# A change to a kernel

A Trainium2 kernel in raw Bass. Each change is traced through the code before it is run; then its result is given, and at the end why.

## The inputs

From the reference program:

~~~python
D_MODEL = 1024
BATCH = 1
SEQ = 512
DEPTH = 2
N_MIXERS = 2
N_LRU_LAYERS = (DEPTH + 1) // 2
N_FOX_LAYERS = DEPTH // 2
EPS = 1e-6
LRU_WIDTH = 1536
LRU_BLOCKS = 12
LRU_BLOCK_W = LRU_WIDTH // LRU_BLOCKS
CONV_WIDTH = 4
LRU_C = 8.0
FOX_HEADS = 16
FOX_HEAD_DIM = 64
FOX_WIDTH = FOX_HEADS * FOX_HEAD_DIM
Q_BLOCK = 128
NEG_INF = -1e30
D_CONV = D_MODEL
CONV_WIDTH_2 = 3
RET_HEADS = 4
RET_QK_DIM = 128
RET_V_DIM = 256
RET_QK = RET_HEADS * RET_QK_DIM
RET_V = RET_HEADS * RET_V_DIM
CHUNK = 128
ROPE_BASE = 10000.0
D_FF = 4 * D_MODEL
MAX_START = 1024
IN_SIZES = (D_CONV, D_CONV, D_CONV, RET_QK, RET_QK, RET_V, RET_V, D_MODEL, D_MODEL)
D_IN = 3 * D_CONV + 2 * RET_QK + 2 * RET_V + 2 * D_MODEL
_drawn_inputs = setup_inputs
def setup_inputs(seed=0):
    out = dict(first_inputs(seed))
    for name, value in second_inputs(seed + 1).items():
        if name != "x":
            out[name + "_2"] = value
    return out
def setup_inputs(seed=0):
    import zlib
    import numpy as np
    out = dict(_drawn_inputs(seed))
    spreads = {}
    factors = {'lru_ba': 8.0,
     'lru_bx': 8.0,
     'ret_norm_2': 7.135,
     'norm_final_2': 8.05,
     'norm_mlp_2': 3.457}
    for name, (base, spread) in spreads.items():
        noise = np.random.default_rng([zlib.crc32(name.encode()), seed]).standard_normal(out[name].shape)
        drawn = base * np.exp(spread * noise) if base else spread * noise
        out[name] = __import__('jax').numpy.asarray(drawn.astype(out[name].dtype))
    for name, factor in factors.items():
        out[name] = (out[name] * factor).astype(out[name].dtype)
    return out
~~~

## The kernel

This version passes the check below. Parts that the changes do not touch are left out, as marked.

~~~python
import math
from contextlib import ExitStack
import numpy as np
import concourse.bass as bass
from concourse import mybir
from concourse.alu_op_type import AluOpType as ALU
F32 = mybir.dt.float32
F32R = mybir.dt.float32r
BF16 = mybir.dt.bfloat16
I32 = mybir.dt.int32
ACT = mybir.ActivationFunctionType
AX_X = mybir.AxisListType.X
P = 128
SEQ = 512
D = 1024
DT = D // P
TT = SEQ // P
EPS = 1e-6
LRU_W = 1536
LT = LRU_W // P
# ... lines 21 to 23 left out
HD = 64
CONV2 = 3
# ... lines 26 to 32 left out
CB, CC, CU, CQ, CK, CV, CG, CGA, CGB = (int(v) for v in np.cumsum(
    [0, D, D, D, RH * RQK, RH * RQK, RH * RV, RH * RV, D]))
KT = 2
CW = KT * 512
# ... lines 37 to 40 left out
V_NG = 0
V_FG = V_NG + 2 * DT
# ... lines 43 to 47 left out
V_BF = V_AP + LT
V_LAYER = V_BF + 1
L_MIX, L_MLP, L_CW, L_RN = 0, DT, 2 * DT, 2 * DT + CONV2 * DT
L_COLS = L_RN + DT
V_NF = V_LAYER + LAYERS * L_COLS
V_COLS = V_NF + DT
# ... lines 54 to 71 left out
def two_pi_parts():
    parts, rest = [], 2 * math.pi
# ... lines 74 to 79 left out
    def __init__(self, kind, chunks=0, turns=0, incs=None, **args):
        self.kind, self.chunks, self.turns, self.args = kind, chunks, turns, args
        self.incs = incs or {}
class Bind:
    def __init__(self, name, value, body):
        self.name, self.value, self.body = name, value, body
SPLIT = {"a_hi": 4, "a_lo": 4}
INCS = {
# ... lines 88 to 115 left out
    "cu": {"vec": 4},
    "cb": {"vec": 16, **SPLIT},
    "ga": {"act_out": 4},
    "merge": {"vec": 4, **SPLIT},
    "up": {"act_out": 4, **SPLIT},
# ... lines 121 to 126 stand in the diff
    def s(kind, chunks=0, turns=0, stats=False, **args):
        incs = dict(INCS[kind])
        if stats:
            for k, v in STATS.items():
                incs[k] = incs.get(k, 0) + v
            if kind in TOKEN_COLUMNS:
                incs["vec"] += TT
        if "at" in args:
            incs = {"vec": 2, "a_hi": 2, "a_lo": 2}
        if "exps" in args:
            incs["act_out"] = incs.get("act_out", 0) + 4
        if args.get("apart"):
            incs = {"act_out": DT // 2, "vec": 2}
        if kind == "fox_gate" and args["part"] == "open":
            incs = {}
        if kind == "v" and args["to"] == "ret":
            incs = {"a_hi": TT}
        if args.get("rescale"):
# ... lines 145 to 155 stand in the diff
    def open_and_close(kind, *between, chunks=4, stats=False, **args):
        n = chunks // 2
        opening = s(kind, n, 0, part="open", **args)
        opening.incs = {}
        return [opening, *between, s(kind, n, 1, stats, part="close", **args)]
    def last_product(chunks, k, gain, **args):
        first, second = norm(gain)
# ... lines 163 to 165 left out
        at = {"b": n // 2, "half": n % 2}
# ... lines 167 to 180 left out
    for n, step in enumerate(lru):
# ... lines 182 to 192 left out
    def up():
# ... lines 194 to 200 left out
    v, g_, gb, turn = s("v", 4, 1, to="ret"), s("g", 4, 1), s("gb", 4, 1), s("ret_turn", 0, 1)
    def retention(**args):
# ... lines 203 to 211 stand in the diff
    def last_quarter(*work):
        return Bind("quarter", QUARTERS - 1, [*up(), *work])
    first = Bind("layer", 0, [*retention(rescale=True), *rest(),
                              last_quarter(*last_product(4, "y", "next", scaled=True))])
    last = Bind("layer", 1, [*retention(), *rest(),
# ... lines 217 to 220 left out
    for step, after in zip(working, working[1:]):
# ... lines 222 to 231 left out
class Chunks:
    def __init__(self, items):
# ... lines 234 to 245 left out
        for chunks, seven in steps + [(AHEAD, False)]:
# ... lines 247 to 251 left out
            first, done = len(self.raw_slot), len(self.operand)
# ... lines 253 to 273 left out
class Tally:
    def __init__(self):
        self.fixed = {k: 0 for k in COUNTED}
# ... lines 277 to 280 left out
    def value(self, name, plus=0, times=1):
        return times * self.fixed[name] + plus
    def var(self, name):
        return next(v for n, v in reversed(self.loops) if n == name)
    def walk(self, items, emit):
        for item in items:
            if isinstance(item, Step):
                before = dict(self.fixed)
# ... lines 289 to 296 left out
def build(nc, stream, xT, vecs, consts, positions, outT):
# ... lines 298 to 306 left out
    with ctx:
# ... lines 308 to 311 left out
        x = sb("x", [P, DT, SEQ], F32)
        h_both = sb("h_both", [P, 2, DT, SEQ], F32R)
# ... lines 314 to 319 stand in the diff
        w_lo = sb("w_lo", [P, RING, CW], F32R)
        arena_at = nc.sbuf_base
        arena = sb("arena", [P, A_WORDS], F32)
        rms = sb("rms", [P, SEQ], F32)
        rms_col = sb("rms_col", [P, TT], F32)
        sumsq = sb("sumsq", [P, SEQ], F32)
        vec_t = sb("vec_t", [P, V_COLS], F32)
# ... lines 327 to 337 left out
        bank = [ctx.enter_context(nc.psum_tensor(f"bank{i}", [P, SEQ], F32)) for i in range(8)]
        def area(at, *shape):
            n = int(np.prod(shape))
            assert at + n <= A_WORDS
            v = arena[:, at:at + n]
            if len(shape) == 2:
                v = v.rearrange("p (a b) -> p a b", a=shape[0])
            return v
        xc = area(0, LT, SEQ)
        u_pad = area(LT * SEQ, 4, SEQ + CONV1 - 1)
        at = LT * SEQ + 4 * (SEQ + CONV1 - 1)
# ... lines 349 to 354 left out
        def halves(row):
            return row.rearrange("p (a b) -> p a b", a=2)
# ... lines 357 to 380 left out
        z_pad = area(8192, 4, SEQ + CONV2 - 1)
        tmp2 = area(8192 + 4 * (SEQ + CONV2 - 1), 2, SEQ)
        decay = area(A_TAIL, RH, SEQ)
        cos_t, sin_t = area(A_TAIL + RH * SEQ, SEQ), area(A_TAIL + RH * SEQ + SEQ, SEQ)
        up_t = area(0, 4, SEQ)
# ... lines 386 to 394 stand in the diff
        raw_sum = area(10752, SEQ)
        fold_h, fold_sq, fold_eps = small[:, 0:DT], small[:, DT:2 * DT], small[:, 2 * DT:2 * DT + 1]
        fox_t = area(6144, 4, SEQ)
# ... lines 398 to 431 left out
        hi_ready = sem("hi_ready")
        lo_ready = sem("lo_ready")
        chunk_used = sem("chunk_used")
        bank_ready = sem("bank_ready")
        evacuated = sem("evacuated")
        a_hi = sem("a_hi")
        a_lo = sem("a_lo")
        act_out = sem("act_out")
        vec = sem("vec")
# ... lines 441 to 450 left out
        summed = sem("summed")
        mixed_hi = sem("mixed_hi")
        mixed_lo = sem("mixed_lo")
# ... lines 454 to 509 left out
        def _(pe):
# ... lines 511 to 532 left out
            def product(step, tile, ready=None, tokens_out=False):
                part = step.args.get("part")
                set_ = 4 * (T.fixed["turn"] % 2)
                k_at = KT * step.args.get("done", step.chunks if part == "close" else 0)
                for c in range(step.chunks):
# ... lines 538 to 554 left out
                    for kt in range(KT):
# ... lines 556 to 563 left out
                        first = k == 0
                        last = part != "open" and c == step.chunks - 1 and kt == KT - 1
                        for n in range(4):
# ... lines 567 to 585 left out
                            if last:
                                mm.then_inc(bank_ready, 1)
                    if c < step.chunks - 1 or part == "open":
                        mm.then_inc(chunk_used, 1)
# ... lines 590 to 592 left out
            def seven_products(step):
                set_ = begin_turn()
                sevens.add(T.fixed["turn"])
                first, lent, sum_, last = (bank[set_ + n] for n in range(4))
                early_t, late_t = slice(0, SEQ // 2), slice(SEQ // 2, SEQ)
# ... lines 598 to 604 stand in the diff
                        (sum_, of_quarter(1, late_t), False, 4, None))
                for place, (to, tile, fresh, seeds, mix) in enumerate(plan):
                    slot = (T.fixed["chunk"] + place) % RING
                    pe.wait_ge(lo_ready, T.value("chunk", place + 1))
                    if mix is not None:
                        pe.wait_ge(mixed_lo, T.mark["mix"] + mix + 1)
                    if seeds:
                        pe.wait_ge(seeded, T.value("seeds", seeds))
# ... lines 613 to 623 left out
                    if place < len(plan) - 1:
                        mm.then_inc(chunk_used, 1)
                    else:
                        mm.then_inc(bank_ready, 4)
            def mix(step):
                T.mark["mix"] = T.value("mixes")
            def up(step):
# ... lines 631 to 769 left out
                def value(pair, j):
                    for hh in (2 * pair, 2 * pair + 1):
                        rows = slice(HD * (hh % 2), HD * (hh % 2) + HD)
                        mm = pe.matmul(bank[7][rows, P * j:SEQ], v_tok[:, j, hh * HD:hh * HD + HD],
                                       probs_t(hh, j), start=j == 0, stop=j == TT - 1)
                    return mm
# ... lines 776 to 842 left out
            def whole_norm(step):
                pe.wait_ge(evacuated, T.value("turn", -4, 4))
                sums, spread = norm_banks(T)
# ... lines 846 to 857 left out
            def nothing(step):
                pass
# ... lines 860 to 863 left out
            kinds = {"prep": prep, "norm": norm, "x": of_h, "gates": gates, "lru_gate": of_h,
                     "residual": of_y, "forget": forget, "fq": of_h, "fk": of_h, "v": of_h,
                     "first_head": attention, "attention": attention, "last_turn": attention,
                     "last_head": attention, "fox_gate": fox_gate, "fold": nothing, "trig": nothing,
# ... lines 868 to 874 stand in the diff
            for n in range(AHEAD + bool(step.args.get("led")), AHEAD + step.chunks):
                yield n, (T.fixed["chunk"] + n) % RING
        def up_pair(n, t):
            return up_t[:, n:n + 2, t].rearrange("p n (a b) -> p n a b", a=2)
        def bank_pair(row):
            return row.rearrange("p (n b a) -> p n a b", n=2, a=2)
        def raw_of(T, n):
            place, raw, group = chunks.operand[T.fixed["chunk"] + n]
# ... lines 883 to 890 left out
        def _(act):
# ... lines 892 to 897 left out
            def round_raw(raw, made, slot, w):
# ... lines 899 to 902 left out
                A.activation(w_hi[:, slot, w], w_raw[:, chunks.raw_slot[raw], w], ACT.Copy).then_inc(hi_ready, 1)
            def split_ahead(step):
# ... lines 905 to 907 left out
                for n, slot in [next_slot(T)] if runs_ahead(step) else split_slots(T, step):
                    if n == RING - 1 and not opened:
                        wait(act, bank_ready, T.value("turn", 0, 4))
                    else:
                        act.wait_ge(chunk_used, T.value("used", n - RING + 1))
                    round_ahead(n, slot)
            owed = []
# ... lines 915 to 927 stand in the diff
                def ahead(n):
# ... lines 929 to 966 stand in the diff
                        act.wait_ge(vec, made + n + 1)
                        hi(n, up_t[:, n, :], slot + n)
                def first_squares():
                    for n in range(2):
                        act.wait_ge(evacuated, done)
                        A.activation(up_t[:, n, :], up_t[:, n, :], ACT.Square).then_inc(act_out, 1)
                def first_highs():
                    for n in range(2):
                        act.wait_ge(act_out, outs + n + 1)
                        hi(n, up_t[:, n, :], slot + n)
# ... lines 977 to 999 stand in the diff
                    return
                if T.fixed["turn"] > 0:
                    wait(act, evacuated, T.value("turn", -4 if late else 0, 4))
                for s, name in ((vec, "vec"), (a_lo, "a_lo"), (act_out, "act_out"), (a_hi, "a_hi")):
                    wait(act, s, T.value(name, -4 if step.kind == "conv" and name == "act_out" else 0))
            def banks(n, plus=0):
                act.wait_ge(bank_ready, T.value("turn", 4 * plus + n + 1, 4))
# ... lines 1007 to 1015 left out
            def hi(n, src, slot):
                A.activation(y_hi[:, slot, :], src, ACT.Copy).then_inc(a_hi, 1)
            def prep(step):
                act.dma_start(vec_t[:, :], vecs).then_inc(vecs_in, 16)
                act.wait_ge(consts_ready, MEMSETS)
                A.activation(small[:, 79:80], eps_t[:, :], ACT.Copy)
                act.wait_ge(vecs_in, 16)
            def rates(step):
                act.wait_ge(consts_ready, CONSTS)
# ... lines 1025 to 1030 stand in the diff
                return vec_t[:, g + k:g + k + 1]
            def norm(step):
# ... lines 1033 to 1035 left out
                if step.args["part"] == 1 and not isinstance(step.args["gain"], int):
# ... lines 1037 to 1039 left out
                    for i in range(DT // 2):
                        k = DT // 2 + i
                        A.activation(h_hi[:, k, :], x[:, k, :], ACT.Copy, scale=gain_column(step, k))\
                            .then_inc(a_hi, 1)
                    return
                for i in range(DT // 2):
                    k = step.args["part"] * DT // 2 + i
                    added(i)
                    A.activation(h_hi[:, k, :], x[:, k, :], ACT.Copy, scale=gain_column(step, k))\
                        .then_inc(a_hi, 1)
# ... lines 1050 to 1079 left out
            def added(i):
# ... lines 1081 to 1246 left out
            def g_step(step):
                in_place(lambda n: sg[:, n, :], ACT.Silu)
            def gb_step(step):
                half = T.var("half")
                in_place(lambda n: m_t[:, half * 4 + n, :], ACT.Sigmoid)
            def ret_proj(step):
# ... lines 1253 to 1272 left out
            def up(step):
                set_ = 4 * (T.fixed["turn"] % 2)
                for n in range(4):
                    banks(n)
                    A.activation(halves(up_t[:, n, :]), in_order(bank[set_ + n][:, :]), ACT.Relu).then_inc(evacuated, 1)
                read, outs, slot = T.value("turn", 0, 4), T.value("act_out"), 4 * step.args["j"]
                def squares_of_all():
                    for n in PART_ORDER:
                        act.wait_ge(evacuated, read + n + 1)
                        A.activation(up_t[:, n, :], up_t[:, n, :], ACT.Square).then_inc(act_out, 1)
                def highs_of_all():
# ... lines 1284 to 1290 stand in the diff
                set_ = 4 * (T.fixed["turn"] % 2)
                to, done = (v_tok, evacuated) if step.args["to"] == "fox" else (rv_hi, a_hi)
                for t in range(TT):
                    banks(t)
                    A.activation(to[:, t, :], bank[set_ + t][:, :], ACT.Copy, scale=rms_col[:, t:t + 1])\
                        .then_inc(done, 1)
# ... lines 1297 to 1325 left out
        def _(dve):
# ... lines 1327 to 1331 left out
            def remainder(n, slot):
                place, first, group = chunks.operand[T.fixed["chunk"] + n]
# ... lines 1334 to 1341 left out
                src = raw[{B21: 3, T3: 1, B22: 2}.get(place, 0)]
# ... lines 1343 to 1361 left out
            def banks(n, plus=0):
                dve.wait_ge(bank_ready, T.value("turn", 4 * plus + n + 1, 4))
            def got(n):
                dve.wait_ge(vec, T.value("vec", n))
            def read(n):
                dve.wait_ge(evacuated, T.value("turn", n + 1, 4))
            def acted(n):
                dve.wait_ge(act_out, T.value("act_out", n))
            def the_bank(n):
                return bank[4 * (T.fixed["turn"] % 2) + n]
            def product_bank(n):
                return in_order(the_bank(n)[:, :])
            def evacuate(tile):
                for n in range(4):
                    banks(n)
                    V.tensor_tensor(halves(tile(n)), product_bank(n), halves(rms[:, :]), ALU.mult).then_inc(evacuated, 1)
# ... lines 1378 to 1428 left out
            def rates(step):
# ... lines 1430 to 1451 left out
                link(V.scalar_tensor_tensor(out=c3, in0=c2, scalar=2.0, in1=c3, op0=ALU.mult, op1=ALU.add))
                link(V.tensor_scalar(rate[:, :], c3, LRU_C / 2, None, ALU.mult))
# ... lines 1454 to 1459 stand in the diff
                return vec_t[:, g + k:g + k + 1]
            def lo_of_h(k, i, gain):
                dve.wait_ge(a_hi, T.value("a_hi", i + 1))
                V.scalar_tensor_tensor(out=h_lo[:, k, :], in0=x[:, k, :], scalar=gain,
                                       in1=h_hi[:, k, :].bitcast(F32), op0=ALU.mult,
                                       op1=ALU.subtract).then_inc(a_lo, 1)
            def add_square(k, square, last):
                acted(square)
                if k == 0:
                    V.tensor_copy(sumsq[:, :], xsq[:, 0, :]).then_inc(vec, 1)
# ... lines 1470 to 1788 left out
            def ret_out(step):
                both = [(t, hh) for t in range(TT) for hh in range(2)]
# ... lines 1791 to 1795 left out
                diff, mean, var = small[:, 48:56], small[:, 56:64], small[:, 64:72]
# ... lines 1797 to 1827 left out
            def g_step(step):
                evacuate(lambda n: sg[:, n, :])
            def gb_step(step):
# ... lines 1831 to 1835 left out
            def ret_proj(step):
                half = T.var("half")
                for n in range(4):
                    banks(n)
                    m = halves(m_t[:, half * 4 + n, :])
                    V.tensor_tensor(m, product_bank(n), m, ALU.mult).then_inc(evacuated, 1)
                if step.args.get("rescale"):
# ... lines 1843 to 1864 stand in the diff
                    vb = 8 * pair
                    if pair:
                        dve.wait_ge(a_lo, T.value("a_lo", 2))
                    for tap in range(CONV2):
                        for q in range(2):
# ... lines 1870 to 1873 left out
                            if tap == 0:
                                V.tensor_scalar(tmp2[:, q, :], z, col, None, ALU.mult).then_inc(vec, 1)
# ... lines 1876 to 1879 left out
                    for q in range(2):
# ... lines 1881 to 1884 left out
                        V.tensor_tensor(z, product_bank(n), z, ALU.mult).then_inc(evacuated, 1)
                    for q in range(2):
                        read(2 * pair + q)
                        V.tensor_tensor(tmp2[:, q, :], tmp2[:, q, :], rms[:, :], ALU.mult).then_inc(vec, 1)
                    for q in range(2):
                        n = 2 * pair + q
                        dve.wait_ge(a_hi, T.value("a_hi", n + 1))
                        V.tensor_tensor(y_lo[:, half * 4 + n, :], tmp2[:, q, :],
                                        y_hi[:, half * 4 + n, :].bitcast(F32), ALU.subtract).then_inc(a_lo, 1)
            def merge(step):
                j = step.args["j"]
                for n in range(4):
                    banks(n)
                    g = halves(ga_t[:, 4 * j + n, :])
                    V.tensor_tensor(g, product_bank(n), g, ALU.mult).then_inc(evacuated, 1)
                for n in range(4):
                    read(n)
# ... lines 1902 to 1964 stand in the diff
                                           op0=ALU.max, op1=ALU.mult).then_inc(vec, 1)
                def last_lows():
# ... lines 1967 to 1971 left out
                if step.args["paired"]:
                    ahead(10)
                    owed.extend((last_lows, first_lows))
                else:
# ... lines 1976 to 1985 stand in the diff
                    for i, n in enumerate(PART_ORDER):
# ... lines 1987 to 1993 stand in the diff
                     "residual": residual, "forget": forget, "log_sig": log_sig, "cumulate": cumulate, "fq": fq_step,
                     "fk": fk_step,
                     "first_head": attention, "attention": attention, "last_turn": attention,
                     "last_head": attention, "fox_gate": fox_gate, "fold": fold, "trig": trig,
# ... lines 1998 to 2004 stand in the diff
                    seven(step)
                    return
                closing = step.args.get("part") == "close" and step.kind in ("x", "lru_gate", "residual")
# ... lines 2008 to 2017 left out
def order_of_weights(lru_w_in, lru_wa, lru_wx, lru_w_out, fox_w_in, fox_w_out, w_in, w_conv_out,
                     w_ret_out, w_o, w_up, w_down):
    def group(w, columns, rows=None):
        w = w[rows] if rows is not None else w
        cols = np.concatenate([w[:, a:a + n] for a, n in columns], axis=1)
        return cols.reshape(-1, KT, P, 512).transpose(0, 2, 1, 3).reshape(-1, P, CW)
    def stored_by_halves(chunks):
        return chunks.reshape(-1, P, KT, 256, 2).transpose(0, 1, 2, 4, 3).reshape(-1, P, CW)
    def quarters(w):
        w = w.reshape(2, DT // 2, P, 2, 2 * P)
        return np.stack([w[k, :, :, n].transpose(1, 0, 2).reshape(P, CW) for k, n in ((0, 0), (0, 1), (1, 1), (1, 0))])
    out = []
    for step, args in flat(schedule()):
        kind = step.kind
        b = args.get("b", 0)
        half = args.get("half", 0)
        layer = args.get("layer", 0)
# ... lines 2035 to 2040 left out
        elif kind == "gates":
            blocks = slice(4 * b + 2 * half, 4 * b + 2 * half + 2)
            both = np.concatenate([lru_wa[blocks], lru_wx[blocks]])
# ... lines 2044 to 2062 left out
        elif kind in ("fq", "fk", "fox_gate") or (kind == "v" and "layer" not in args):
            at = {"fq": 0, "fk": D, "v": 2 * D, "fox_gate": 3 * D}[kind]
            out.append(group(fox_w_in, [(at + 512 * half, 512)], rows))
            if kind == "v":
                out[-1] = stored_by_halves(out[-1])
# ... lines 2068 to 2075 stand in the diff
            out.append(group(w_ret_out[layer], [(512 * half, 512)]))
        elif kind == "merge":
            out.append(group(w_conv_out[layer], [(512 * j, 512)]))
        elif kind == "up":
# ... lines 2080 to 2085 left out
    half = RQK // 2
# ... lines 2087 to 2125 left out
    args = [nc.dram_tensor(f"in_{k}", v.shape, mybir.dt.from_np(v.dtype), kind="ExternalInput").ap()
            for k, v in arrays.items()]
# ... lines 2128 to 2131 left out
~~~

## The check

Each version is built for the chip and then run in the instruction-level simulator with its race detector on. The run must end, and the outputs must be finite and agree with the reference within bounds. A version can fail by a data race, a semaphore race, a deadlock, NaN or inf, wrong values, a read of memory that it has not written, or a refusal by the build. The simulator fills memory that was never written with NaN and refuses most reads of bytes that still belong to an earlier tile.

## Change 1, to the kernel above

~~~diff
--- before.py
+++ after.py
@@ -121,6 +121,7 @@
     "mix": {"act_out": DT // 2, "sums": 12, "mixes": 2},
     "final": {"act_out": 1, "vec": 1},
 }
+SEVEN_INCS = {"up": {"vec": 4, "act_out": 2}, "cc": {"vec": 3}, "cu": {"vec": 8}}
 STATS = {"stats": 1, "sumsq_read": 1, "vec": 1}
 TOKEN_COLUMNS = ("forget", "qk")
 def schedule():
@@ -145,11 +146,13 @@
             incs["vec"] = incs.get("vec", 0) + 1 + DT
         if args.get("seven"):
             chunks = len(SEVEN)
-            incs = {**incs, "vec": 4, "act_out": 2, "seeds": 4}
+            incs = {**incs, **SEVEN_INCS[kind], "seeds": 4}
         if args.get("scaled"):
             incs["vec"] = incs.get("vec", 0) + 4
+        if kind == "mix" and args.get("rest"):
+            incs = {**incs, "sums": 16, "vec": 2}
         if args.get("mixing"):
-            incs = {**incs, "sums": 4, "mixes": 2}
+            incs = {**incs, "sums": 4 if kind == "up" else 0, "mixes": 2}
         return Step(kind, chunks, turns, incs, stats=stats, **args)
     def norm(gain):
         return [s("norm", gain=gain, part=0), s("norm", gain=gain, part=1)]
@@ -203,9 +206,12 @@
         return [s("enter"), Bind("half", 0, [s("qk", 4, 1, True), v, *scores, g_, *outs]),
                 Bind("half", 1, [v]), Bind("half", 0, [turn]), Bind("half", 1, [s("qk", 4, 1), g_, *scores]),
                 Bind("half", 0, [gb]), Bind("half", 1, [*outs, gb, turn]),
-                Bind("half", 0, [s("ret_proj", 4, 1, **args)]), Bind("half", 1, [s("ret_proj", 4, 1)])]
+                Bind("half", 0, [s("mix", rest=True), s("ret_proj", 4, 1, led=True, **args)]), Bind("half", 1, [s("ret_proj", 4, 1)])]
     def rest():
-        return [*(Bind("half", n, [s("cc", 4, 1), s("cu", 4, 1), s("cb", 4, 1), s("ga", 4, 1)]) for n in range(2)),
+        def both(**args):
+            return [s("cc", 0, 1, seven=True, **args), s("cu", 0, 1, seven=True)]
+        return [Bind("half", 0, [*both(mixing=True), s("ga", 4, 1), s("cb", 4, 1)]),
+                Bind("half", 1, [*both(), s("cb", 4, 1), s("ga", 4, 1)]),
                 s("merge", 4, 1, j=0), s("merge", 4, 1, j=1), *last_product(4, "m", "mlp"),
                 Bind("quarter", 0, [*first_up(), *down(True)]),
                 *(Bind("quarter", n, [*up(), *down()]) for n in range(1, QUARTERS - 1))]
@@ -314,6 +320,7 @@
         h_hi, h_lo = h_both[:, 0], h_both[:, 1]
         y_hi_at = nc.sbuf_base
         y_hi = sb("y_hi", [P, LT, SEQ], F32R)
+        y_lo_at = nc.sbuf_base
         y_lo = sb("y_lo", [P, LT, SEQ], F32R)
         w_raw = sb("w_raw", [P, RING, CW], F32)
         w_hi = sb("w_hi", [P, RING, CW], F32R)
@@ -386,9 +393,32 @@
         mixed_raw = area(MIX_AT + 4 * CW, 4, CW)
         mixed = nc.alloc_sbuf_tensor_at("mixed", [P, 2, 4, DT // 2, SEQ // 2], F32R, offset=arena_at + 4 * MIX_AT)
         early = area(MIX_AT + 8 * CW, DT // 2, SEQ // 2)
+        y_lo_raw = nc.alloc_sbuf_tensor_at("y_lo_raw", [P, LT * SEQ], F32, offset=y_lo_at)
+        def in_rest(step):
+            return step.args.get("rest") or step.kind in ("cc", "cu")
+        def mixed_at(n):
+            return {0: 8, 1: 10, 2: 4, 3: 6}[n]
+        def mixed_part(step, part, n):
+            if not in_rest(step):
+                return mixed[:, part, n]
+            return (y_hi, y_lo)[part][:, mixed_at(n):mixed_at(n) + 2, :].rearrange("p a (c t) -> p (a c) t", c=2)
+        def mixed_sum(step, n):
+            if not in_rest(step):
+                return mixed_raw[:, n, :]
+            if n < 2:
+                return y_lo_raw[:, mixed_at(n) * SEQ:(mixed_at(n) + 2) * SEQ]
+            return area(8192 if n == 2 else 5120, CW)
+        def early_of(step):
+            return area(4096, DT // 2, SEQ // 2) if in_rest(step) else early
+        kept_rest = area(6144, 4, SEQ)
+        squared_rms = sumsq[:, :]
+        def z_pair(n, t):
+            return z_pad[:, n:n + 2, CONV2 - 1 + t.start:CONV2 - 1 + t.stop].rearrange("p n (a b) -> p n a b", a=2)
+        def tmp_pair(q):
+            return tmp2[:, q, :].rearrange("p (n a b) -> p n a b", n=2, a=2)
         kept_t = nc.alloc_sbuf_tensor_at("kept_t", [P, 4, SEQ], F32, offset=y_hi_at + 4 * DT * SEQ)
-        def kept(T, n):
-            return kept_t[:, 2 * (T.fixed["turn"] % 2) + n, :]
+        def kept(T, step, n):
+            return (kept_rest if in_rest(step) else kept_t)[:, 2 * (T.fixed["turn"] % 2) + n, :]
         xsq = area(0, 2, SEQ)
         raw_sq = area(8704, 2, SEQ)
         last_sq = area(0, DT // 2, SEQ)
@@ -598,7 +628,7 @@
                 def of_quarter(k_half, t):
                     return lambda part, k: h_both[:, part, 4 * k_half + k, t]
                 def of_mixed(n):
-                    return lambda part, k: mixed[:, part, n, k, :]
+                    return lambda part, k: mixed_part(step, part, n)[:, k, :]
                 plan = ((first, of_quarter(0, early_t), True, 0, None), (lent, of_mixed(0), True, 0, 0),
                         (sum_, of_mixed(1), False, 1, 1), (first, of_quarter(1, early_t), False, 1, None),
                         (sum_, of_mixed(2), False, 3, 2), (last, of_mixed(3), False, 3, 3),
@@ -868,7 +898,7 @@
                      "log_sig": nothing, "cumulate": nothing, "rates": nothing, "enter": enter, "gate_mul": gate_mul, "conv": conv,
                      "taps": nothing, "input_gate": nothing, "scan": nothing, "squares": nothing,
                      "qk": of_h, "ret_scores": ret_scores, "ret_out": ret_out, "ret_turn": ret_turn,
-                     "g": of_h, "gb": of_h, "ret_proj": of_y, "cc": of_h, "cu": of_h, "cb": of_h,
+                     "g": of_h, "gb": of_h, "ret_proj": of_y, "cc": seven_products, "cu": seven_products, "cb": of_h,
                      "ga": of_h, "merge": of_y, "up": up, "mix": mix, "final": whole_norm}
             T.walk(steps, lambda step: kinds[step.kind](step))
         def split_slots(T, step):
@@ -915,13 +945,11 @@
             def pay(count=None):
                 for _ in range(len(owed) if count is None else min(count, len(owed))):
                     owed.pop(0)()
-            def nothing():
-                pass
             def seven(step):
                 part_before[0] = None
                 set_ = 4 * (T.fixed["turn"] % 2)
                 first, lent, sum_, last = (bank[set_ + n][:, :] for n in range(4))
-                slot = 4 * step.args["j"]
+                slot = 4 * step.args.get("j", 0)
                 before, done = T.value("turn", 0, 4), T.value("turn", 4, 4)
                 def products(n):
                     act.wait_ge(chunk_used, T.value("used", n))
@@ -929,38 +957,69 @@
                     round_ahead(n, (T.fixed["chunk"] + n) % RING)
                 def keep(out, src):
                     A.activation(out, src, ACT.Copy).then_inc(seeded, 1)
-                def positive(src, t):
-                    return A.activation(up_pair(0, t), bank_pair(src), ACT.Relu)
+                def mixed_highs():
+                    for n in (2, 3):
+                        mixed_high(step, n, T.value("sums", step.incs["sums"]))
+                def tiles_out(src, t):
+                    if step.kind == "up":
+                        return A.activation(up_pair(0, t), bank_pair(src), ACT.Relu)
+                    return A.activation(z_pair(0, t), bank_pair(src), ACT.Copy)
+                def first_out():
+                    if step.kind == "cu":
+                        return
+                    act.wait_ge(a_lo, T.value("a_lo"))
+                    act.wait_ge(evacuated, before)
+                    if step.kind == "cc":
+                        act.wait_ge(vec, T.value("vec"))
+                    tiles_out(first, slice(0, SEQ // 2)).then_inc(evacuated, 1)
                 if not step.args.get("led"):
                     act.wait_ge(bank_ready, before)
                     ahead(3)
                 products(1)
                 keep(sum_, first)
-                pay(2)
-                ahead(4)
-                products(2)
-                keep(kept(T, 0), lent)
-                pay(1)
-                if step.args.get("mixing"):
-                    mixed_high(2, T.value("sums", 4))
-                    mixed_high(3, T.value("sums"))
-                products(3)
-                keep(last, sum_)
-                ahead(5)
-                pay(1)
-                ahead(6)
-                products(4)
-                act.wait_ge(a_lo, T.value("a_lo"))
-                act.wait_ge(evacuated, before)
-                positive(first, slice(0, SEQ // 2)).then_inc(evacuated, 1)
-                ahead(7)
-                products(5)
-                keep(kept(T, 1), sum_)
+                if step.kind == "up" and step.args.get("mixing"):
+                    ahead(4)
+                    products(2)
+                    keep(kept(T, step, 0), lent)
+                    mixed_highs()
+                    products(3)
+                    keep(last, sum_)
+                    ahead(5)
+                    pay(1)
+                    ahead(6)
+                    products(4)
+                    ahead(7)
+                    products(5)
+                    keep(kept(T, step, 1), sum_)
+                    pay(1)
+                    first_out()
+                else:
+                    pay(2)
+                    ahead(4)
+                    products(2)
+                    keep(kept(T, step, 0), lent)
+                    pay(1)
+                    if step.args.get("mixing"):
+                        mixed_highs()
+                    products(3)
+                    keep(last, sum_)
+                    ahead(5)
+                    pay(1)
+                    ahead(6)
+                    products(4)
+                    if not step.args.get("mixing"):
+                        first_out()
+                    ahead(7)
+                    products(5)
+                    keep(kept(T, step, 1), sum_)
+                    if step.args.get("mixing"):
+                        first_out()
                 ahead(8)
                 products(6)
                 ahead(9)
                 act.wait_ge(bank_ready, done)
-                positive(sum_, slice(SEQ // 2, SEQ)).then_inc(evacuated, 3)
+                if step.kind != "cu":
+                    tiles_out(sum_, slice(SEQ // 2, SEQ)).then_inc(evacuated, 3)
                 outs, made, next_slot_ = T.value("act_out"), T.value("vec"), (T.fixed["chunk"] + 10) % RING
                 def last_highs():
                     for n in (2, 3):
@@ -977,23 +1036,24 @@
                 raw, combined_at = raw_of(T, 10)
                 def next_chunk():
                     round_raw(raw, combined_at, next_slot_, slice(0, CW))
+                rest = (last_highs, first_squares, first_highs) if step.kind == "up" else ()
                 if step.args["paired"]:
-                    owed.extend((next_chunk, last_highs, first_squares, first_highs))
+                    owed.extend((next_chunk, *rest))
                 else:
-                    last_highs()
-                    next_chunk()
-                    first_squares()
-                    first_highs()
-            def mixed_high(n, sums):
+                    for part in (*rest[:1], next_chunk, *rest[1:]):
+                        part()
+            def mixed_high(step, n, sums):
                 act.wait_ge(summed, sums)
-                A.activation(mixed[:, 0, n], mixed_raw[:, n, :].rearrange("p (a b) -> p a b", a=DT // 2),
+                A.activation(mixed_part(step, 0, n), mixed_sum(step, n).rearrange("p (a b) -> p a b", a=DT // 2),
                              ACT.Copy).then_inc(mixed_hi, 1)
             def mix(step):
+                if in_rest(step):
+                    act.wait_ge(vec, T.value("vec", 1))
                 for k in range(DT // 2):
-                    A.activation(early[:, k, :], x[:, k, SEQ // 2:SEQ], ACT.Copy,
+                    A.activation(early_of(step)[:, k, :], x[:, k, SEQ // 2:SEQ], ACT.Copy,
                                  scale=gain_column(step, k)).then_inc(act_out, 1)
                 for n in range(2):
-                    mixed_high(n, T.value("sums", 4 * n + 4))
+                    mixed_high(step, n, T.value("sums", 4 * n + 4))
             def join(step):
                 late = step.args.get("beside") or step.kind in ("taps", "norm", "squares", "fold", "final")
                 if T.fixed["turn"] == 0 and step.kind == "norm":
@@ -1025,6 +1085,8 @@
                 act.wait_ge(rates_v, 1)
                 A.activation(small[:, 0:LT], small[:, 0:LT], ACT.Exp, scale=-1.0).then_inc(rates_a, 1)
             def gain_column(step, k):
+                if step.args.get("rest"):
+                    return fold_h[:, k:k + 1]
                 g = step.args.get("gain", "mlp")
                 if not isinstance(g, int):
                     g = V_LAYER + {"next": L_COLS + L_MIX, "mlp": L_MLP}[g] + T.var("layer") * L_COLS
@@ -1284,7 +1346,7 @@
                     for i, n in enumerate(PART_ORDER):
                         act.wait_ge(act_out, outs + i + 1)
                         hi(n, up_t[:, n, :], slot + n)
-                owed.extend((squares_of_all, nothing, nothing, highs_of_all))
+                owed.extend((squares_of_all, highs_of_all))
                 if not step.args.get("owing"):
                     pay()
             def v_step(step):
@@ -1454,6 +1516,8 @@
                 link(V.tensor_scalar(rate_m2[:, :], c3, -LRU_C, None, ALU.mult))
                 assert count[0] == RATES_V, count
             def gain_column(step, k):
+                if step.args.get("rest"):
+                    return fold_h[:, k:k + 1]
                 g = step.args.get("gain", "mlp")
                 if not isinstance(g, int):
                     g = V_LAYER + {"next": L_COLS + L_MIX, "mlp": L_MLP}[g] + T.var("layer") * L_COLS
@@ -1843,22 +1907,10 @@
                     dve.wait_ge(raw_sum_read, 1)
                     V.reciprocal(raw_sum, raw_sum).then_inc(vec, 1)
                     got(1)
+                    dve.wait_ge(summed, T.value("sums"))
                     for k in range(DT):
                         V.scalar_tensor_tensor(out=x[:, k, :], in0=x[:, k, :], scalar=vec_t[:, V_FG + k:V_FG + k + 1],
                                                in1=raw_sum, op0=ALU.mult, op1=ALU.mult).then_inc(vec, 1)
-            def cc_step(step):
-                V.memset(z_pad[:, :, 0:CONV2 - 1], 0.0).then_inc(vec, 1)
-                evacuate(lambda n: z_pad[:, n, CONV2 - 1:])
-            def cu_step(step):
-                for n in range(4):
-                    banks(n)
-                    if n >= 2:
-                        got(n - 1)
-                    V.tensor_tensor(halves(tmp2[:, n % 2, :]), product_bank(n), halves(rms[:, :]), ALU.mult)\
-                        .then_inc(evacuated, 1)
-                    read(n)
-                    z = z_pad[:, n, CONV2 - 1:]
-                    V.tensor_tensor(z, z, tmp2[:, n % 2, :], ALU.mult).then_inc(vec, 1)
             def cb_step(step):
                 half = T.var("half")
                 for pair in range(2):
@@ -1902,63 +1954,114 @@
                     g = ga_t[:, 4 * j + n, :]
                     V.tensor_tensor(g, g, m_t[:, 4 * j + n, :], ALU.add).then_inc(vec, 1)
                 split_lo(lambda n: ga_t[:, 4 * j + n, :], lambda n: 8 + n if j == 0 else n)
+            def mixed_k(step, n, k):
+                return mixed_sum(step, n)[:, SEQ // 2 * k:SEQ // 2 * (k + 1)]
             def sums_of(n, step):
                 after = {0: 0, 1: 4, 2: 0, 3: 8}[n]
                 for k in range(DT // 2):
                     far, op = {0: (4, ALU.add), 1: (0, ALU.subtract), 2: (0, ALU.subtract), 3: (4, ALU.add)}[n]
                     t = slice(SEQ // 2, SEQ) if n == 0 else slice(0, SEQ // 2)
-                    added = early[:, k, :] if n in (0, 2) else mixed_k({1: 0, 3: 1}[n], k)
+                    added = early_of(step)[:, k, :] if n in (0, 2) else mixed_k(step, {1: 0, 3: 1}[n], k)
                     if n == 0:
                         acted(k + 1)
                     elif after:
                         dve.wait_ge(summed, T.value("sums", after - 4 + k + 1))
-                    V.scalar_tensor_tensor(out=mixed_k(n, k), in0=x[:, far + k, t], scalar=gain_column(step, far + k),
+                    V.scalar_tensor_tensor(out=mixed_k(step, n, k), in0=x[:, far + k, t], scalar=gain_column(step, far + k),
                                            in1=added, op0=ALU.mult, op1=op).then_inc(summed, 1)
-            def mixed_low(n, sums, highs):
+            def mixed_low(step, n, sums, highs):
                 dve.wait_ge(summed, sums)
                 dve.wait_ge(mixed_hi, highs)
-                V.tensor_tensor(mixed[:, 1, n], mixed_raw[:, n, :].rearrange("p (a b) -> p a b", a=DT // 2),
-                                mixed[:, 0, n].bitcast(F32), ALU.subtract).then_inc(mixed_lo, 1)
+                V.tensor_tensor(mixed_part(step, 1, n), mixed_sum(step, n).rearrange("p (a b) -> p a b", a=DT // 2),
+                                mixed_part(step, 0, n).bitcast(F32), ALU.subtract).then_inc(mixed_lo, 1)
             def mix(step):
                 split_ahead(step)
-                for n in (0, 1, 3):
+                if in_rest(step):
+                    gain = vec_t[:, V_LAYER + T.var("layer") * L_COLS + L_MIX:][:, 0:DT]
+                    if T.var("layer") == 0:
+                        V.tensor_tensor(fold_h, vec_t[:, V_FG:V_FG + DT], gain, ALU.mult).then_inc(vec, 1)
+                    else:
+                        V.tensor_copy(fold_h, gain).then_inc(vec, 1)
+                    V.tensor_tensor(squared_rms, rms[:, :], rms[:, :], ALU.mult).then_inc(vec, 1)
+                    got(1)
+                for n in (0, 1, 3, 2) if in_rest(step) else (0, 1, 3):
                     sums_of(n, step)
                 for n in range(2):
-                    mixed_low(n, T.value("sums", 12), T.value("mixes", n + 1))
+                    mixed_low(step, n, T.value("sums", step.incs["sums"]), T.value("mixes", n + 1))
             owed = []
             def pay(count=None):
                 for _ in range(len(owed) if count is None else min(count, len(owed))):
                     owed.pop(0)()
             def seven(step):
-                last = bank_pair(the_bank(3)[:, :])
-                kept_lent, kept_sum = (bank_pair(kept(T, n)) for n in range(2))
-                slot, highs = 4 * step.args["j"], T.value("a_hi")
+                first, sum_, last = (bank_pair(the_bank(n)[:, :]) for n in (0, 2, 3))
+                kept_lent, kept_sum = (bank_pair(kept(T, step, n)) for n in range(2))
+                early_t, late_t = slice(0, SEQ // 2), slice(SEQ // 2, SEQ)
+                slot, highs = 4 * step.args.get("j", 0), T.value("a_hi")
+                kind, mixing = step.kind, step.args.get("mixing")
                 def ahead(n):
                     remainder(n, (T.fixed["chunk"] + n) % RING)
                 def low(n, count):
                     dve.wait_ge(a_hi, highs + count)
                     V.tensor_tensor(y_lo[:, slot + n, :], up_t[:, n, :], y_hi[:, slot + n, :].bitcast(F32),
                                     ALU.subtract).then_inc(a_lo, 1)
-                if step.args.get("mixing"):
+                def mixed_lows():
+                    for n in (2, 3):
+                        mixed_low(step, n, T.value("sums", step.incs["sums"]), T.value("mixes", n - 1))
+                def times(z, out, count):
+                    got(count)
+                    V.tensor_tensor(z, out, z, ALU.mult).then_inc(vec, 1)
+                if kind == "up" and mixing:
                     sums_of(2, step)
                 if not step.args.get("led"):
                     ahead(3)
-                pay(1)
-                ahead(4)
-                if step.args.get("mixing"):
-                    for n in (2, 3):
-                        mixed_low(n, T.value("sums", 4), T.value("mixes", n - 1))
-                ahead(5)
-                pay(1)
-                for n in range(6, 9):
-                    ahead(n)
+                if kind == "up" and mixing:
+                    ahead(4)
+                    mixed_lows()
+                    for n in (5, 6, 7):
+                        ahead(n)
+                    pay(1)
+                else:
+                    pay(1)
+                    ahead(4)
+                    if mixing:
+                        mixed_lows()
+                    ahead(5)
+                    pay(1)
+                    ahead(6)
+                    ahead(7)
+                ahead(8)
                 dve.wait_ge(a_lo, T.value("a_lo"))
                 dve.wait_ge(evacuated, T.value("turn", 0, 4))
+                dve.wait_ge(vec, T.value("vec"))
+                if kind == "cc":
+                    if mixing:
+                        dve.wait_ge(mixed_lo, T.value("mixes", 2))
+                    V.memset(z_pad[:, :, 0:CONV2 - 1], 0.0).then_inc(vec, 1)
+                if kind == "cu":
+                    dve.wait_ge(chunk_used, T.value("used", 4))
+                    V.tensor_tensor(z_pair(0, early_t), first, z_pair(0, early_t), ALU.mult).then_inc(evacuated, 1)
+                out = {"up": lambda t: up_pair(2, t), "cc": lambda t: z_pair(2, t),
+                       "cu": lambda t: tmp_pair(0 if t == late_t else 1)}[kind]
                 dve.wait_ge(seeded, T.value("seeds", 4))
-                V.tensor_tensor(up_pair(2, slice(SEQ // 2, SEQ)), kept_sum, kept_lent, ALU.add).then_inc(vec, 1)
+                V.tensor_tensor(out(late_t), kept_sum, kept_lent, ALU.add).then_inc(vec, 1)
+                if kind == "cu":
+                    times(z_pair(2, late_t), out(late_t), 1)
                 ahead(9)
                 dve.wait_ge(chunk_used, T.value("used", 6))
-                V.tensor_tensor(up_pair(2, slice(0, SEQ // 2)), last, kept_lent, ALU.add).then_inc(vec, 1)
+                V.tensor_tensor(out(early_t), last, kept_lent, ALU.add).then_inc(vec, 1)
+                if kind == "cc":
+                    ahead(10)
+                    return
+                if kind == "cu":
+                    times(z_pair(2, early_t), out(early_t), 3)
+                    ahead(10)
+                    dve.wait_ge(bank_ready, T.value("turn", 4, 4))
+                    V.tensor_tensor(z_pair(0, late_t), sum_, z_pair(0, late_t), ALU.mult).then_inc(evacuated, 3)
+                    got(4)
+                    dve.wait_ge(evacuated, T.value("turn", 4, 4))
+                    for n in range(4):
+                        z = z_pad[:, n, CONV2 - 1:]
+                        V.tensor_tensor(z, z, squared_rms, ALU.mult).then_inc(vec, 1)
+                    return
                 got(2)
                 for n in range(2, 4):
                     V.scalar_tensor_tensor(out=up_t[:, n, :], in0=up_t[:, n, :], scalar=0.0, in1=up_t[:, n, :],
@@ -1976,10 +2079,6 @@
                     last_lows()
                     ahead(10)
                     first_lows()
-            def mixed_k(n, k):
-                return mixed_raw[:, n, SEQ // 2 * k:SEQ // 2 * (k + 1)]
-            def nothing():
-                pass
             def up(step):
                 highs, slot = T.value("a_hi"), 4 * step.args["j"]
                 def lows_of_all():
@@ -1987,7 +2086,7 @@
                         dve.wait_ge(a_hi, highs + i + 1)
                         V.tensor_tensor(y_lo[:, slot + n, :], up_t[:, n, :], y_hi[:, slot + n, :].bitcast(F32),
                                         ALU.subtract).then_inc(a_lo, 1)
-                owed.extend((nothing, lows_of_all))
+                owed.append(lows_of_all)
                 if not step.args.get("owing"):
                     pay()
             kinds = {"prep": prep, "norm": norm, "x": x_step, "lru_gate": lru_gate,
@@ -1998,7 +2097,7 @@
                      "rates": rates, "gate_mul": gate_mul, "conv": conv, "input_gate": input_gate,
                      "scan": scan, "squares": squares,
                      "qk": qk_step, "ret_scores": ret_scores, "ret_out": ret_out, "ret_turn": ret_turn, "v": v_step,
-                     "g": g_step, "gb": gb_step, "ret_proj": ret_proj, "cc": cc_step, "cu": cu_step,
+                     "g": g_step, "gb": gb_step, "ret_proj": ret_proj,
                      "cb": cb_step, "ga": ga_step, "merge": merge, "up": up, "mix": mix, "final": final}
             def emit(step):
                 if step.args.get("seven"):
@@ -2068,8 +2167,8 @@
         elif kind == "qk":
             out.append(group(w_in[layer], [(CQ + 256 * half, 256), (CK + 256 * half, 256)]))
         elif kind in ("v", "g", "gb", "cc", "cu", "cb", "ga"):
-            at = {"v": CV, "g": CG, "gb": CGB, "cc": CC, "cu": CU, "cb": CB, "ga": CGA}[kind]
-            out.append(group(w_in[layer], [(at + 512 * half, 512)]))
+            at = {"v": CV, "g": CG, "gb": CGB, "cc": CC, "cu": CU, "cb": CB, "ga": CGA}[kind] + 512 * half
+            out.append(quarters(w_in[layer][:, at:at + 512]) if args.get("seven") else group(w_in[layer], [(at, 512)]))
             if kind == "v":
                 out[-1] = stored_by_halves(out[-1])
         elif kind == "ret_proj":
~~~

### Trace

1. The diff, in order.
- `SEVEN_INCS`: `up` vec 4, act_out 2; `cc` vec 3; `cu` vec 8. Mix with `rest` has sums 16, vec 2. `mixing` has sums 0 outside `up`.
- Schedule: a rest mix goes before `ret_proj` half 0, which gains `led=True`. `cc` and `cu` become seven-product steps. Half 0 runs ga then cb, half 1 cb then ga.
- Buffers: `y_lo_at`, alias `y_lo_raw`, helper views, `kept_rest`, `squared_rms` on `sumsq`.
- PE reads `mixed_part`; its kinds change.
- Act: `seven` is reordered, `mixed_high` and `mix` take the step, `nothing` goes.
- DVE: `gain_column`, a `summed` wait before the rescale, `cc_step` and `cu_step` removed, `mix` and `seven` extended.
- Weights: `quarters` for seven `cc` and `cu`.

2. Counts. DVE in `cc`: memset 1, late add 2, early add 3, matching vec 3. In `cu`: late add 1, `times` 2, early add 3, `times` 4, then four multiplies, giving 8. `evacuated` is 1+3 on Act in `cc` and 1+3 on DVE in `cu`, the 4 of one turn. `keep` runs four times, so seeds 4. The rest mix does 4×4 = 16 sums, `fold_h` and `squared_rms` = 2 vec, 4 act_out, 2 mixes. `cc` mixing adds 2 mixes. All agree.

3. Arena words. `early_of` is 4096..5120, sum 3 is 5120..6144, `kept_rest` 6144..8192, sum 2 is 8192..9216. `z_pad` is 8192..10248 and `tmp2` 10248..11272. Sum 2 overlaps `z_pad` rows 0 and 1. Can Act overwrite sum 2 before its low part is made? In mixing `cc`, `first_out()` follows `products(5)`. The fifth `chunk_used` comes from place 4, `of_mixed(2)`, before which PE waited `mixed_lo` at mark+3. The low part of sum 2 was therefore complete. The DVE memset of columns 0:2 waits `mixed_lo` for both new mixes. The overlap closes.

4. Tiles of y. Mixed 0 and 1 lie in tiles 8..11, 2 and 3 in 4..7. `ret_proj` has 4 chunks of `KT = 2`, so it reads tiles 0..7. The mix before it writes only 8..11. Tiles 4..7 are written in `cc`, where Act has passed `products(2)`; PE is then beyond `ret_proj`. `cb` half 0 writes tiles 0..3. `cb` half 1 writes 4..7 after the last `cu`. `merge` writes 8..11 later still. No live operand is lost.

5. In-place low part. For n = 0, `mixed_low` reads `y_lo_raw` tiles 8..9 and writes `y_lo` 8..9 at identical addresses. Sum 3 reads sum 1, and sum 1 reads sum 0; both must precede the overwrite. `mixed_low` waits `summed` at +16 and `mixed_hi` at n+1, so Act and all sums are done. PE operands are written under F32R names in both halves.

6. Order of sums: 0, 1, 3, 2. For n = 1, `after` is 4, waiting k+1. For n = 3, `after` is 8, waiting 4+k+1, which are the increments of sum 1. Sum 2 needs only early, covered by `acted(4)` in sum 0.

7. Gains and x. Layer 0 uses raw x with FG times the mix gain; layer 1 copies its own L_MIX. `ret_proj` rescales x in layer 0. Could that precede the sums? It waits `summed` at T.value("sums"), including the 16. Act's early reads of x were awaited through `acted`. Act itself reads `fold_h` after vec +1, DVE after `got(1)`. `z = cc*cu*rms²` is produced by the last four multiplies, equal to the old result.

8. Hazards in `cu`. DVE reads `first` after `chunk_used` +4, place 3 being its last write. Act's read of `first` was `keep(sum_, first)`, and PE waited seed 1 before place 3. `z_pair(0, early)` was written by Act in `cc` with `evacuated`, which DVE awaits at turn+0. The last multiplies wait vec 4 and `evacuated` +4. DVE reads `sum_` only after `bank_ready` +4. `last` is read after used +6, its last writer being place 5.

9. Deadlock between paired `cc` and `cu`. DVE in `cc` runs `ahead(10)` before `cu`, while Act owes `next_chunk` until after `products(1)` of `cu`. PE place 0 of `cu` needs the low of chunk 7, supplied by `ahead(7)` earlier. The `cu` bank set is the other one. Act passes, pays `next_chunk`, and DVE continues. No cycle arises.

10. Reordered mixing `up`. Act: ahead(4), products(2), highs, products(3), ahead(5), pay, ahead(6), products(4), ahead(7), products(5), pay. DVE: sums, ahead(4), lows, 5, 6, 7, then `lows_of_all`, needing the highs that Act pays after place 4. Place 4 needs only chunk 4 and mixed 2. Act then waits `a_lo`, which DVE supplies. With the `nothing` entries gone, both owed lists match their pay counts.

11. Bank reuse. In `cc`, `evacuated` does not cover DVE's read of `last`. The set's next user is `ga`, two turns on; its chunks need `lo_ready` from DVE instructions issued after that read. The Trainium skill states a strict FIFO for this engine, so the read lies in front.

12. `kept_rest` alternates by parity: `cc` and `cu` use separate pairs, and the next `cc` is four turns later. `squared_rms` sits in `sumsq`; the schedule has no stats step between the mix and the last `cu`. The Act view `z_pair` has the same p n a b form as `up_pair`, and all rows are F32 in SBUF or PSUM. `quarters` reshapes 1024×512 to 4 chunks of P×1024.

13. `cb` reads z finished under vec 5..8. The removed `cu_step` contained `got(n - 1)`. Whether `cb` waits on the newest vec is in left-out lines, as are `ga_t`, `paired` and the general DVE join; the Act join does await vec. Nothing printed contradicts them.

14. Weighing. No printed line gives a certain fault. The riskiest new access is Act writing `z_pad` over sum 2, closed by `products(5)` with PE's `mixed_lo` wait. The remaining risk lies in hidden waits at `cb`. The forecast is a pass.

Verdict before the run: it passes the check (chance of passing: 80 in 100).

### Result

The version passed the check. It also gave the right result on a Trainium2 chip.

## Why change 1 passed

A near version failed with a data race:

~~~text
RaceCondition: Single-core race (core 0)
WRITE(w_hi) without proper synchronization with prior op READ(w_hi) which is PE instruction #3888, but this WRITE is only synchronized with PE instructions through #3886.
Prior Instruction I-5470 :  PE Matmult out=[dt.float32@bank2_set:[[512, 128], [1, 256]]] in=[dt.float32r@h_both_set+6400:[[8192, 128], [1, 128], [128, 2]], dt.float32r@w_hi_set:[[4096, 128], [1, 128]]] start_tensor_calc=False stop_tensor_calc=False tile_size=(128, 128) tile_position=(0, 0) 
[cut]
~~~

From that version to this one:

~~~diff
--- before.py
+++ after.py
@@ -1018,6 +1018,6 @@
                 products(6)
                 ahead(9)
+                act.wait_ge(bank_ready, done)
                 if step.kind != "cu":
-                    act.wait_ge(bank_ready, done)
                     tiles_out(sum_, slice(SEQ // 2, SEQ)).then_inc(evacuated, 3)
                 outs, made, next_slot_ = T.value("act_out"), T.value("vec"), (T.fixed["chunk"] + 10) % RING
~~~

The tightest place is the refill after the seventh chunk of `cu`. `slot = (T.fixed["chunk"] + place) % RING` and `next_slot_ = (T.fixed["chunk"] + 10) % RING` name one slot: the message's `w_hi` row of 4096 words over `CW` 1024 gives `RING` 4, and 10 and 6 differ by 4. Places 0 to 5 signal `chunk_used`; place 6 does not, it gives `mm.then_inc(bank_ready, 4)`. So `products(6)` proves only that place 5 is done, and only `act.wait_ge(bank_ready, done)` orders `next_chunk` after place 6.

The near version held that wait inside `if step.kind != "cu":`. In `cu` Act gives no `evacuated` increment and its `keep` copies all come before `products(6)`, so it could refill the slot early. The message's unordered READ fits place 6: `bank2` is `sum_` of set 0, and `h_both` offset 6400 is 4096 + 4×512 + 256, the low part, k 4, late half, which only `of_quarter(1, late_t)` reads. The writer is not named; likely it is `next_chunk`.

The rule comes from the code and the message: a slot may be refilled only when the refill is synchronized with its last reader, here by the wait on `bank_ready`.

Sum 2 under `z_pad` is also held, by `products(5)` and the `mixed_lo` waits.

The trace in hindsight. The forecast was right, but no step decided it on the narrowest point: step 9 follows `next_chunk` for deadlock and never asks who last read its `w_hi` slot. Step 14 calls `z_pad` over sum 2 the riskiest access; that closure is sound.

False: step 10, "Place 4 needs only chunk 4 and mixed 2": the plan also demands 3 seeds, which Act's keeps of `sum_`, `kept` 0 and `last` supply. Step 11, "The set's next user is ga": true in half 0; in half 1 it is `cb`.

Steps 9 and 13 rest on left-out lines (`paired`, `remainder`'s waits, `cb`'s waits). The pass settles the doubt about `cb` reading finished z, and shows no deadlock.

To carry over. When a step stops evacuating on an engine that also refills a weight ring, check that the wait dropped or made conditional with the evacuation was not also the only order between the refill and the last reader of that slot. Compare the slot indices modulo the ring, and note which semaphore the last chunk signals.
